# A change to a kernel

A Trainium2 kernel in raw Bass. Each change is traced through the code before it is run; then its result is given, and at the end why.

## The inputs

From the reference program:

~~~python
D_MODEL = 1024
BATCH = 1
SEQ = 512
DEPTH = 2
GRID_W = 64
CTX_LEN = 256
HEAD_DIM = 64
GROUP_W = D_MODEL // 4
N_HEADS = GROUP_W // HEAD_DIM
N_KV_HEADS = N_HEADS // 2
GQ = N_HEADS // N_KV_HEADS
KV_W = N_KV_HEADS * HEAD_DIM
IN_W = 5 * GROUP_W + 2 * (GROUP_W + 2 * KV_W)
SHORT_CONV = 3
CONF_CONV = 31
WINDOW = 128
Q_BLOCK = 128
N_EXPERTS = 16
EXPERT_FF = D_MODEL
CAPACITY_FACTOR = 2
ROPE_THETA = 10000.0
EPS = 1e-6
DEPTH_2 = 1
GDN_HEADS = 4
GDN_HEAD_DIM = 128
GDN_WIDTH = GDN_HEADS * GDN_HEAD_DIM
CONV_WIDTH = 4
CHUNK = 64
SWA_HEADS = 8
SWA_HEAD_DIM = 64
SWA_WIDTH = SWA_HEADS * SWA_HEAD_DIM
DILATED_CONFIGS = ((128, 1), (512, 4), (2048, 16))
BAND_BLOCK = 128
MIX_WIDTH = GDN_WIDTH + SWA_WIDTH
IN_SIZES = (3 * GDN_WIDTH, GDN_WIDTH, GDN_HEADS, GDN_HEADS, SWA_WIDTH, SWA_WIDTH, SWA_WIDTH)
IN_COLS = sum(IN_SIZES)
IN_SPLITS = tuple(int(c) for c in np.cumsum(IN_SIZES)[:-1])
D_FF = 2816
FFN_CONV_WIDTH = 3
RMS_EPS = 1e-6
L2_EPS = 1e-6
def setup_inputs(seed=0):
    out = dict(first_inputs(seed))
    for name, value in second_inputs(seed + 1).items():
        if name != "x":
            out[name + "_2"] = value
    return out
def setup_inputs(seed=0):
    import zlib
    import numpy as np
    out = dict(_drawn_inputs(seed))
    spreads = {}
    factors = {'ada_b': 2.932,
     'norm1_g': 6.313,
     'norm2_g': 6.537,
     'conv_b_b': 64.0,
     'conv_ln_g': 200.0,
     'conv_ln_b': 200.0,
     'sink': 8.0,
     'q_norm_g': 57.565,
     'k_norm_g': 179.969,
     'final_g': 4.461,
     'ln1_2': 3.564,
     'gdn_norm_2': 6.349,
     'ln2_2': 11.122,
     'ln_f_2': 21.485}
    for name, (base, spread) in spreads.items():
        noise = np.random.default_rng([zlib.crc32(name.encode()), seed]).standard_normal(out[name].shape)
        drawn = base * np.exp(spread * noise) if base else spread * noise
        out[name] = __import__('jax').numpy.asarray(drawn.astype(out[name].dtype))
    for name, factor in factors.items():
        out[name] = (out[name] * factor).astype(out[name].dtype)
    return out
~~~

## The kernel

This version passes the check below. Parts that the changes do not touch are left out, as marked.

~~~python
import numpy as np
import concourse.bass as bass
from concourse import mybir
from contextlib import ExitStack
F32 = mybir.dt.float32
F32R = mybir.dt.float32r
U32 = mybir.dt.uint32
ALU = mybir.AluOpType
ACT = mybir.ActivationFunctionType
AX = mybir.AxisListType
D = 1024
NRING = 3
# ... lines 13 to 21 left out
V_LN1, V_LN2, V_CQ, V_FC = V_L + 2 * V_LN, V_L + 2 * V_LN + 8, V_L + 2 * V_LN + 16, V_L + 2 * V_LN + 64
NVEC = V_FC + 66
R_GDN, R_SINK, R_QK = 0, 128, 136
# ... lines 25 to 30 stand in the diff
        self.sem, self.n, self.at, self.sure = sem, 0, {}, False
    def __call__(self, *names):
        self.n += 1
        for name in names:
            name = name if isinstance(name, tuple) else (name,)
            assert self.at.get(name, self.n) == self.n, name
            self.at[name] = self.n
        return 1
    def __getitem__(self, name):
        name = name if isinstance(name, tuple) else (name,)
        return self.at[name] if self.sure else self.at.get(name, 1)
# ... lines 42 to 49 left out
class Ring:
    def __init__(self, slots, freed):
        self.slots, self.freed, self.i = slots, freed, -1
    def take(self, *free):
        self.i += 1
        k, before = self.slots[self.i % len(self.slots)], {}
# ... lines 56 to 59 left out
        return k, [(done.sem, n) for done, n in before.items()]
# ... lines 61 to 69 left out
def weight_steps():
    loads, steps, laid = [], [], {}
    def add(name, lead, row, nk, col, w, mode):
        if mode == "f":
            halves = [(0, 8, c, min(256, w - c)) for c in range(0, w, 256)]
        else:
            halves = [(k, min(4, nk - k), 0, w) for k in range(0, nk, 4)]
        for k0, nj, c0, cw in halves:
            ld = dict(name=name, lead=lead, row=row + 128 * k0, col=col + c0, nj=nj, cw=cw, at=laid.get(name, 0),
                      steps=[], slots=(0, 1, 2))
            laid[name] = ld["at"] + 128 * nj * cw
            loads.append(ld)
            if mode == "raw":
                parts = [(None, k0, nj, 0)]
            elif mode == "f":
                parts = [((slice(0, 8), slice(c, min(c + 128, cw))), 0, 8, c0 + c) for c in range(0, cw, 128)]
            else:
                parts = [((slice(j, j + 2), slice(0, cw)), k0 + j, 2, 0) for j in range(0, nj, 2)]
            for part, kk, n, cc in parts:
                st = dict(i=len(steps), load=len(loads) - 1, raw=mode == "raw", part=part, k0=kk, n=n, c0=cc)
                ld["steps"].append(st)
                steps.append(st)
# ... lines 92 to 95 left out
    for l in range(2):
        first, start = len(loads), len(steps)
        for c0, cw in ((768, 512), (0, 512), (512, 256)):
# ... lines 99 to 108 left out
        for e in range(17):
# ... lines 110 to 116 left out
            if e == 0:
                wide = len(loads) - (4 if l else 5)
        if l == 1:
            for ld in loads[first + 1:wide]:
                ld["slots"] = (0, 1, 2, 3)
        for ld in loads[wide:]:
            ld["slots"] = (7, 8, 9, 4, 5, 6, 10, 0, 1, 2, 3) if l else (4, 5, 6, 8, 3, 12, 13, 9, 11, 1, 2, 0)
        for ld in loads[wide - (4 if l else 3):]:
            ld["expert"] = True
        if l == 0:
            last = len(loads)
            ada(1, LATE)
            for ld in loads[last:]:
# ... lines 130 to 136 stand in the diff
    add("w_in2", (), 0, 8, 1536, 512, "k")
    third, mix = len(loads), len(steps)
    for half in (0, 512):
        for k0 in (512, 0) if half == 0 else (0, 512):
            add("w_out2", (), k0, 4, half, 512, "k")
    for r0, r1 in FFN:
        for c0 in range(r0, r1, 512):
            for wt in ("w_gate2", "w_up2"):
                add(wt, (), 0, 8, c0, min(512, r1 - c0), "f")
        for half in (0, 512):
            add("w_down2", (), r0, (r1 - r0) // 128, half, 512, "k")
    for ld in loads[third:]:
        ld["slots"] = (0, 1, 2, 3)
    for st in steps[mix:mix + LOOK + 1]:
# ... lines 151 to 154 left out
    for ld in loads:
# ... lines 156 to 159 left out
        ld.update(slot=k, n=count[k], before=last.get(k), after=split if k in (4, 5, 6, 10) else None)
# ... lines 161 to 165 left out
        for st in ld["steps"]:
# ... lines 167 to 173 left out
    next(ld for ld in loads if ld["slot"] == NRING)["rows"] = True
    next(ld for ld in loads if ld["slot"] == NRING and ld["lead"][0])["sums"] = True
    next(ld for ld in loads[third:] if ld["slot"] == NRING)["scratch"] = True
# ... lines 177 to 198 left out
def attention_plan(l, need_ctx):
    T = 6
    items = [(m, t, h) for m in range(2) for t in range(T if need_ctx else 4) for h in (0, 2, 1, 3)]
    parts = [0, 1] if need_ctx else [0]
    units = [(0, u) for u in range(4, 12)] + [(1, u) for u in EARLY] if need_ctx else []
    plan, keys, now = [], [], [0]
# ... lines 205 to 316 left out
def experts_plan(need_ctx):
    T = 6 if need_ctx else 4
    plan, late, work = [], [], []
# ... lines 320 to 431 left out
def second_plan():
    plan = []
    later = [("col", n, c) for n in ("qb", "kb") for c in range(4)] + [("tok", n, k) for n in ("vb", "z") for k in (0, 2, 4, 6)]
    units = (4, 5, 6, 7, 0, 1, 2, 3)
    for k, piece in enumerate(later):
        if 0 < k <= 8:
            plan.append(("sum", k - 1, units[k - 1]))
        if k < 8:
            plan.append(("square", k, units[k], units[k - 2]))
        plan.append(piece)
# ... lines 442 to 448 stand in the diff
            plan += [("turn", k - 5, 4), ("values", k - 5)]
        if k == 9:
            plan.append(("eg",))
# ... lines 452 to 482 left out
        while chunks and k >= starts[chunks[0]]:
            plan.append(chunks.pop(0))
    assert not chunks
# ... lines 486 to 492 stand in the diff
        def sem(name):
            return es.enter_context(nc.semaphore(name))
# ... lines 495 to 497 left out
        RT_W = sb("ROUTER", 128, 2, 8, 32)
        X = sb("X", 128, 6, D)
        RING = sb("RING", 128, NRING, 2048)
        with nc.sbuf_tensor("WHL", [128, 2, NQ, 1024], F32R) as WHL:
            WH, WL = WHL[:, 0, :, :], WHL[:, 1, :, :]
# ... lines 503 to 506 left out
        SM = sb("SM", 128, 512)
# ... lines 508 to 513 left out
        with nc.sbuf_tensor("AS", [128, 15360], F32R) as AS:
# ... lines 515 to 529 left out
        rows_in, mask_in, bias_in = sem("rows_in"), sem("mask_in"), [sem(f"bias_in{i}") for i in range(2)]
        weights_in = [sem(f"weights_in{i}") for i in range(NRING + 11)]
        P, A, V, G = Done(pe), Done(act), Done(dve), Done(pool)
        N_CONSTS = 16 * 3
        def ar(off, *dims):
            return shaped(AR, off, dims)
        def rf(off, *dims):
            return shaped(RF, off, dims)
        def asp(off, *dims):
            return shaped(AS, off, dims)
# ... lines 540 to 546 stand in the diff
            return weights_at[ld["name"]][ld["at"]:ld["at"] + 128 * n].rearrange("(p n) -> p n", n=n)
        def landing(ld):
            if ld["slot"] < NRING:
# ... lines 550 to 554 left out
            else:
                b = (rf(8192, 2048), rf(10240, 2048), ar(4096, 2048), rf(6144, 2048), ar(2048, 2048),
                     *(X[:, t:t + 2, :].rearrange("p a b -> p (a b)") for t in (0, 2)))[ld["slot"] - NRING - 4]
            return b[:, 0:ld["nj"] * ld["cw"]]
        def load_buffer(ld):
            return landing(ld).rearrange("p (j n) -> p j n", j=ld["nj"])
        def halves(st):
            nj, cw = st["n"], st["part"][1].stop - st["part"][1].start
            h, lo = WH[:, st["q"], 0:nj * cw], WL[:, st["q"], 0:nj * cw]
            return h.rearrange("p (j n) -> p j n", j=nj), lo.rearrange("p (j n) -> p j n", j=nj)
        where = {}
        def held(*key):
            k = where.get(key, (0,))
            return PS[:, 512 * k[0]:512 * k[-1] + 512]
# ... lines 569 to 628 left out
        GX, GC = ar(0, 1024), ar(1024, 1024)[0:64, :]
# ... lines 630 to 632 left out
        CD, CE = [rf(8704, 512), rf(9216, 512)], [rf(9728, 512), ar(10688, 512)]
        HTH2, HTL2 = rr(0, 8, 512), rr(4096, 8, 512)
        XG, HN2, JUNK = ar(0, 4, 1024), ar(4096, 4, 1024), [ar(8192 + 1024 * t, 1024) for t in range(4)]
        KTOK, VTOK = ar(0, 4, 4, 128), ar(2048, 4, 4, 128)
        C = ar(4096, 12, 512)
# ... lines 638 to 646 stand in the diff
        BIAS = [ar(14336, 512), ar(14848, 512)]
        UU, TT_, AT, AQ = rf(0, 4, 512), rf(2048, 4, 512), rf(4096, 4, 512), rf(6144, 4, 512)
        WS = [XS[:, 512 * i:512 * i + 512] for i in range(4)]
        CMS = [CON[:, C_ROPE:C_ROPE + 512], TM0, TM1, ROW[:, R_QK:R_QK + 512]]
        AZ, RESET = TM0[0:4, :], TM1[0:4, :]
        SQ = [CMS[0], CMS[3]]
        BC, GCC, EG, KDC = (SM[:, 16 * i:16 * i + 16] for i in (8, 9, 10, 11))
        DL = SM[:, 192:208].rearrange("p (h t) -> p h t", t=4)
        RW, NWT = ar(8192, 4, 4, 128), ar(6144, 4, 512)
        ST, VNS, OS = AT[:, 0, :], [AT[:, 1, :], AT[:, 2, :]], [AT[:, 3, :], CMS[0]]
        YAT = rf(2048, 4, 512)
        YH2 = [asp(512 * j, 512) for j in range(4)] + [rr(8192 + 512 * j, 512) for j in range(4)]
# ... lines 659 to 670 left out
        def sync(e):
# ... lines 672 to 675 left out
            for ld in loads:
                if "consts" in ld:
                    e.dma_start(CON[:, C_MP:NCONST], consts[:, C_MP:NCONST]).then_inc(consts_in, 16)
                    e.dma_start(ROW[:, :], rows.to_broadcast([128, NROW])).then_inc(consts_in, 16)
                    e.dma_start(SM[0:4, 500:502], heads).then_inc(consts_in, 16)
                if "router" in ld:
                    for l in range(2):
                        e.dma_start(RT_W[:, l, :, :], router[l].rearrange("(j p) e -> p j e", p=128)).then_inc(router_in, 16)
# ... lines 684 to 699 left out
                if ld["before"] is not None:
                    for st in ld["before"]["steps"]:
                        if st["raw"]:
                            e.wait_ge(pe, P["w", st["i"]])
                        elif st["pool"]:
                            e.wait_ge(pool, G["lo", st["i"]])
                        else:
                            e.wait_ge(dve, V["lo", st["i"]])
# ... lines 708 to 723 left out
        def tensor(e):
            todo, freed = iter(steps), {}
            every = Ring([(i,) for i in range(8)], freed)
            def bank(ring, key, *free):
                k, before = ring.take(*free)
                for s, n in before:
                    e.wait_ge(s, n)
                where[key] = k
                return held(*key)
            def weights():
# ... lines 734 to 738 left out
                if st["pool"]:
                    e.wait_ge(pool, G["lo", st["i"]])
                else:
                    e.wait_ge(dve, V["lo", st["i"]])
# ... lines 743 to 780 left out
            def project(l, need_ctx):
# ... lines 782 to 785 left out
                for f, s, t0, n in order:
                    if f not in got:
                        got[f] = weights()
                    st, h, lo = got[f]
# ... lines 790 to 808 left out
                for m in range(2):
                    for t in range(6):
                        where["pm", l, m, t] = None
                    for _ in range(4):
                        st, h, lo = weights()
# ... lines 814 to 840 left out
            def turn_keys(ring, l, m, t, need_ctx):
# ... lines 842 to 844 left out
                if m:
                    e.wait_ge(pool, G["rt", l, m, t])
# ... lines 847 to 857 left out
            def attend(l, need_ctx):
# ... lines 859 to 864 left out
                for what, *k in plans[l][0]:
# ... lines 866 to 920 left out
                    elif what == "values":
# ... lines 922 to 924 left out
                        at = [blocks_of(l, i - 1 + r, m, t) for r in range(2)]
# ... lines 926 to 946 left out
            def route(l, need_ctx):
                T = 6 if need_ctx else 4
# ... lines 949 to 1094 left out
            def columns(names, fresh=None, ring=every):
                for c, name in enumerate(names):
                    st, h, lo = weights()
# ... lines 1098 to 1154 left out
            def between():
                flow, rule = Ring([(i,) for i in range(4)], freed), Ring([(i,) for i in range(4, 8)], freed)
                mix_steps = {}
                for what, *k in plan2:
# ... lines 1159 to 1184 left out
                    elif what == "scalars":
                        o = bank(rule, ("scalars",), (V, ("scalars",)))
                        e.wait_ge(dve, V["g",])
                        turned(o, 4, [BR[:, z] for z in tiles4], ("br",))
                        turned(o[:, 16:32], 4, [GR[:, z] for z in tiles4], ("scalars",))
# ... lines 1190 to 1196 stand in the diff
                        for z in tiles4:
# ... lines 1198 to 1204 stand in the diff
                        for z in tiles4:
                            ins = e.matmul(o[:, z], C[:, 4 + h, z], C[:, h, z], start=True, stop=True)
                        ins.then_inc(pe, P(("kq", h)))
# ... lines 1208 to 1212 left out
                    elif what == "cm":
                        n, h = k
                        o = bank(rule, ("cm", n, h), (A, ("ws", n, h)))
                        e.wait_ge(pool, G["cm", n, h])
# ... lines 1217 to 1235 left out
                    elif what == "nw":
# ... lines 1237 to 1239 left out
                        e.wait_ge(pool, G["rw", 3])
# ... lines 1241 to 1257 left out
                    elif what == "out":
                        t, = k
                        z, vn = tiles4[t], VNS[t % 2]
                        if t < 3:
                            o = bank(rule, ("ds", t), (V, ("state", t)))
                            e.wait_ge(act, A["vnew", t])
                            e.wait_ge(pool, G["kdec", t])
# ... lines 1265 to 1291 left out
            for l in range(2):
# ... lines 1293 to 1300 left out
                if need_ctx:
                    for n, u in enumerate(LATE):
                        for q in range(2):
                            ada(every, 1, u, q)
                        if n:
                            ada(every, 1, LATE[n - 1], 3)
                    ada(every, 1, LATE[-1], 3)
# ... lines 1308 to 1320 stand in the diff
                for n in range(4 * (1 - half), 8 - 4 * half, 2):
                    turn = 4 * (1 - half)
                    tokens(every, ("mix2", half), V, 8, n, lambda j: YH2[(j + turn) % 8], lambda j: YL2[(j + turn) % 8])
            tokens(every, ("mix2", 1), V, 8, 4, lambda j: YH2[j], lambda j: YL2[j], 4, 2)
# ... lines 1325 to 1338 left out
        def scalar(e):
            todo = iter(ahead)
            def weights():
                for st in next(todo):
# ... lines 1343 to 1354 left out
                    e.activation(h, load_buffer(ld)[:, js, cs], ACT.Copy).then_inc(act, A(("hi", st["i"])))
            def ada(l, u, q):
                if q < 2:
                    weights()
                elif q == 2:
# ... lines 1360 to 1362 left out
                    e.activation(ROW4, held("ada", l, u), ACT.Copy).then_inc(act, A(("adarow", l, u)))
            def preload(fn, c):
                e.activation(SM[0:1, c:c + 1], CON[0:1, C_ONE:C_ONE + 1], fn)
            def square(dst, key, t, src, c):
                e.activation(dst, src[:, t, :], ACT.Square, accum_out=SM[:, c + t:c + t + 1]).then_inc(act, A(("ss", key, t)))
            def root(key, t, c):
                e.wait_ge(dve, V["ms", key, t])
                e.activation(SM[:, c + t:c + t + 1], SM[:, c + t:c + t + 1], ACT.Sqrt).then_inc(act, A(("rms", key, t)))
# ... lines 1371 to 1438 left out
            def roots(l, need_ctx):
# ... lines 1440 to 1443 left out
                e.activation(SM[:, 16:52], SM[:, 16:52], ACT.Sqrt).then_inc(act, A(("drms", l)))
# ... lines 1445 to 1458 left out
            def attend(l, need_ctx):
# ... lines 1460 to 1464 left out
                for what, *k in plans[l][0]:
# ... lines 1466 to 1481 left out
                    elif what == "halve":
                        z = slice(0, 768 if need_ctx else 512)
                        e.wait_ge(dve, V["gated", l, 1 if need_ctx else 0, 1])
                        for j in range(2):
                            e.activation(YHI[j][:, z], YT[:, j, z], ACT.Copy).then_inc(act, A(("yhi", l, j)))
# ... lines 1487 to 1505 left out
                    elif what == "flip":
# ... lines 1507 to 1512 left out
                        e.activation(ETB[i % 4][:, 0:n1], held("eT", l, i)[:, 0:n1], ACT.Copy).then_inc(act, A(("eT", l, i)))
# ... lines 1514 to 1526 left out
                    elif what == "values":
# ... lines 1528 to 1531 left out
                        e.activation(SHARE[i // 2 % 2], held("pv", l, i)[:, 128:256], ACT.Copy).then_inc(act, A(("pv", l, i)))
                A.at["attended", l] = A.n
            def mix_out(l):
                z = slice(0, 512 if l else 768)
                e.wait_ge(dve, V["attended", l])
                for j in range(2, 8):
                    src = YT[:, j, z] if j < 4 else YT2[:, j - 4, z]
                    e.activation(YHI[j][:, z], src, ACT.Copy).then_inc(act, A(("yhi", l, j)))
# ... lines 1540 to 1545 left out
            def route(l, need_ctx):
                T = 6 if need_ctx else 4
# ... lines 1548 to 1555 left out
                e.activation(PARTS[:, 0:512], held("parts", l, 0), ACT.Copy).then_inc(act, A(("parts", l, 0)))
# ... lines 1557 to 1560 left out
            def experts(l, need_ctx):
                T, n_ = (6, 96) if need_ctx else (4, 64)
                for what, *k in plans[l][1]:
# ... lines 1564 to 1583 left out
                    elif what == "low2":
# ... lines 1585 to 1587 left out
                        e.activation(CU[n % 2][0:32, :], CT[n % 2][32:64, :], ACT.Copy).then_inc(act, A(("low2", l, n)))
# ... lines 1589 to 1604 left out
                    elif what == "result":
# ... lines 1606 to 1616 left out
                        elif stage == 1:
                            e.wait_ge(dve, V["downB", l, ex, half])
                            e.activation(CE[i % 2][0:32, :], CD[i % 2][32:64, :], ACT.Copy).then_inc(act, A(("dn2", l, i)))
# ... lines 1620 to 1633 left out
                    elif what == "route":
# ... lines 1635 to 1639 left out
                        e.activation(st[:, 0:512], held("route", l, g, 0), ACT.Copy).then_inc(act, A(("route", l, g, 0)))
# ... lines 1641 to 1661 left out
            def attend2(i):
# ... lines 1663 to 1684 left out
                if 0 <= i - 4 < n_items:
                    h, qt = heads2[i - 4]
                    if h % 2 and qt == 3:
                        e.wait_ge(pe, P["ybT", h // 2])
                        e.activation(YBT[:, h // 2, :], held("ybT", h // 2), ACT.Copy).then_inc(act, A(("ybT", h // 2)))
            def between():
                for what, *k in plan2:
                    if what == "col":
# ... lines 1693 to 1695 left out
                        e.activation((QB if name == "qb" else KB)[:, c, :], held(name, c), ACT.Copy).then_inc(act, A((name, c)))
                    elif what == "tok":
                        name, n = k
                        weights()
                        for t in range(4 if n == 6 else 0):
                            e.wait_ge(pe, P[name, t])
                            if name == "vb":
                                e.activation(VB[:, t, :], held(name, t), ACT.Copy).then_inc(act, A((name, t)))
# ... lines 1704 to 1716 left out
                    elif what == "turn":
                        t, f0 = k
                        e.wait_ge(pe, P["tok", t, f0])
# ... lines 1720 to 1725 stand in the diff
                    elif what == "decay":
                        h, = k
                        e.wait_ge(dve, V["dec", h])
                        e.activation(WS[h], WS[h], ACT.Exp).then_inc(act, A(("dec", h)))
                        e.wait_ge(pe, P["gb", h])
                        e.activation(CMS[h], held("gb", h), ACT.Exp).then_inc(act, A(("egb", h)))
                    elif what == "kdc":
                        e.activation(KDC, KDC, ACT.Exp).then_inc(act, A(("kdc",)))
                    elif what == "first":
                        h, = k
                        e.wait_ge(pe, P["u0T", h])
                        e.activation(TT_[:, h, :], held("u0T", h), ACT.Copy).then_inc(act, A(("u0T", h)))
                    elif what == "cm":
# ... lines 1739 to 1742 left out
                        e.activation(WS[h], held("cm", n, h), ACT.Copy).then_inc(act, A(("ws", n, h)))
                    elif what == "nw":
                        h, = k
                        e.wait_ge(pe, P["nw", h])
                        e.activation(NWT[:, h, :], held("nw", h), ACT.Copy, scale=-1.0).then_inc(act, A(("nw", h)))
                    elif what == "vnew":
# ... lines 1749 to 1752 left out
                        e.activation(VNS[t % 2], held("vnew", t), ACT.Copy).then_inc(act, A(("vnew", t)))
# ... lines 1754 to 1769 left out
                    elif what == "y2":
# ... lines 1771 to 1776 left out
                        e.activation(YH2[j], YAT[:, j, :] if j < 4 else YBT[:, j - 4, :], ACT.Copy).then_inc(act, A(("y2", j)))
# ... lines 1778 to 1792 left out
            for l in range(2):
                need_ctx = l == 0
                T = 6 if need_ctx else 4
# ... lines 1796 to 1808 left out
                if l:
                    e.wait_ge(pe, P["logits", 1])
                    e.dma_start(FG, frow[0:1, :].to_broadcast([128, D])).then_inc(rows_in, 16)
# ... lines 1812 to 1817 left out
            for half, c in enumerate((28, 0)):
                z = slice(512 * half, 512 * half + 512)
                for t in range(4):
                    e.wait_ge(dve, V["sent", 1, 7, t, half])
                    e.activation(HN2[:, t, z], X[:, t, z], ACT.Square, accum_out=SM[:, c + t:c + t + 1]
# ... lines 1823 to 1825 left out
            for t in range(4):
                e.wait_ge(pool, G["xg", t])
                square(JUNK[t], "2b", t, XG, 16)
                if t:
                    root("2b", t - 1, 20)
                else:
# ... lines 1832 to 1844 stand in the diff
            e.activation(AZ, AZ, ACT.Exp, scale=-1.0).then_inc(act, A(("gexp",)))
            e.wait_ge(dve, V["gone"])
            e.activation(AZ, AZ, ACT.Ln).then_inc(act, A(("gln",)))
            e.activation(SM[0:4, 502:503], SM[0:4, 500:501], ACT.Exp).then_inc(act, A(("alog",)))
# ... lines 1849 to 1854 left out
            e.dma_start(VECY, frow[1:2, :].to_broadcast([128, D])).then_inc(rows_in, 16)
# ... lines 1856 to 1858 left out
            for part, r0, pairs in ffn_plan():
# ... lines 1860 to 1864 left out
                for n, (f, fl) in enumerate(pairs):
# ... lines 1866 to 1869 left out
                    e.activation(GH[:, fl, :], GS[(slot + n) % 6], ACT.Copy).then_inc(act, A(("gh", f)))
# ... lines 1871 to 1877 left out
        def vector(e):
            todo = iter(ahead)
            def weights():
                for st in next(todo):
                    if st["raw"] or st["pool"]:
                        continue
                    h, lo = halves(st)
                    js, cs = st["part"]
                    e.wait_ge(act, A["hi", st["i"]])
                    e.tensor_tensor(lo, load_buffer(loads[st["load"]])[:, js, cs], h.bitcast(F32), ALU.subtract
                                    ).then_inc(dve, V(("lo", st["i"])))
# ... lines 1889 to 1906 left out
            def mean_square(key, t, c=0):
                e.wait_ge(act, A["ss", key, t])
                e.tensor_scalar(SM[:, 6 + t:7 + t], SM[:, t:t + 1], 1.0 / D, EPS, ALU.mult, ALU.add).then_inc(dve, V(("ms", key, t)))
# ... lines 1910 to 1939 left out
            def project(l, need_ctx):
# ... lines 1941 to 1944 left out
                def convolve_some():
                    for s, tap in pieces[:each]:
# ... lines 1947 to 1955 left out
                        else:
                            j, i = tap
                            d, w = j - 15, vb + V_CB + 2 * j + i
                            lo, hi = max(0, -d), min(n, n - d)
# ... lines 1960 to 2018 left out
            def mean_heads(l, need_ctx):
# ... lines 2020 to 2022 left out
                e.tensor_scalar(SM[:, 16:52], SM[:, 16:52], 1.0 / 64, EPS, ALU.mult, ALU.add).then_inc(dve, V(("dms", l)))
# ... lines 2024 to 2079 left out
            def attend(l, need_ctx):
# ... lines 2081 to 2084 left out
                for what, *k in plans[l][0]:
# ... lines 2086 to 2091 left out
                    elif what == "inverse":
                        e.wait_ge(act, A["drms", l])
                        e.reciprocal(SM[:, 16:52], SM[:, 16:52]).then_inc(dve, V(("rinv", l)))
# ... lines 2095 to 2196 left out
            def route(l, need_ctx):
                T = 6 if need_ctx else 4
# ... lines 2199 to 2218 left out
                e.tensor_tensor(a3, l3, mxb, ALU.subtract).then_inc(dve, V(("centred", l)))
# ... lines 2220 to 2243 left out
                for s, t0, n in streams(l)[:2 if need_ctx else 1]:
                    e.wait_ge(pe, P["posT", l, s])
                    e.tensor_copy(ar(6240 + 16 * t0, 16 * n), held("posT", l, s)[:, 0:16 * n]).then_inc(dve, V(("pos", l, s)))
# ... lines 2247 to 2389 left out
            def split2(hi, lo, name, vcol):
                for j in range(8):
                    e.wait_ge(act, A[name, j])
                    e.scalar_tensor_tensor(lo[:, j, :], held(name, j), VEC[:, vcol + j:vcol + j + 1],
                                           hi[:, j, :].bitcast(F32), ALU.mult, ALU.subtract).then_inc(dve, V((name, j)))
# ... lines 2395 to 2422 left out
            def between():
                idb = IDN.unsqueeze(1).to_broadcast([128, 4, 128])
                m0 = CON[:, C_LEV:C_LEV + 128].unsqueeze(1).to_broadcast([128, 4, 128])
                for what, *k in plan2:
# ... lines 2427 to 2440 left out
                    elif what == "unit":
                        i, f = k
                        wk = WS[i % 2]
                        e.wait_ge(act, A["norm2", f])
                        e.reciprocal(wk, wk).then_inc(dve, V())
# ... lines 2446 to 2451 stand in the diff
                    elif what == "decay":
                        h, = k
                        gb = held("gb", h)
                        e.wait_ge(pe, P["gb", h])
                        e.wait_ge(dve, V.n)
                        for t, z in enumerate(tiles4):
                            gc = GCC[:, 4 * t + h:4 * t + h + 1]
                            e.tensor_scalar(WS[h][:, z], gb[:, z], gc, 0.0, ALU.subtract, ALU.min).then_inc(dve, V())
                            names = [("dec", h)] if t == 3 else []
                            e.tensor_tensor(KDC[:, 4 * t + h:4 * t + h + 1], gb[:, 128 * t + 127:128 * t + 128], gc, ALU.subtract
                                            ).then_inc(dve, V(*names))
                    elif what == "head":
# ... lines 2464 to 2466 left out
                        e.wait_ge(pool, G["causal", h])
                        e.tensor_tensor(AT[:, h, :], held("kk", h), WS[h], ALU.mult).then_inc(dve, V(("kkd", h)))
                        e.wait_ge(dve, V.n)
                        e.wait_ge(pe, P["bb", h])
                        e.tensor_tensor(AT[:, h, :], held("bb", h), AT[:, h, :], ALU.mult).then_inc(dve, V(("at", h)))
# ... lines 2472 to 2547 left out
            for l in range(2):
                need_ctx = l == 0
                T = 6 if need_ctx else 4
# ... lines 2551 to 2566 left out
            def norm_scale(t):
# ... lines 2568 to 2571 left out
                e.tensor_scalar(rr_, r2, SM[:, 6 + t:7 + t], None, ALU.mult).then_inc(dve, V())
# ... lines 2573 to 2580 left out
            for t in range(4):
# ... lines 2582 to 2584 left out
                else:
                    e.wait_ge(act, A["rms", "2a", 3])
                    e.reciprocal(SM[:, 6:10], SM[:, 6:10]).then_inc(dve, V())
                e.wait_ge(act, A["ss", "2b", t])
                e.wait_ge(dve, V.n)
                e.tensor_scalar(r2, SM[:, 16 + t:17 + t], r, r, ALU.mult, ALU.mult).then_inc(dve, V())
                e.wait_ge(dve, V.n)
                e.tensor_scalar(r2, r2, 1.0 / D, EPS, ALU.mult, ALU.add).then_inc(dve, V(("ms", "2b", t)))
# ... lines 2593 to 2595 left out
            split2(HTH2, HTL2, "xT", V_LN1)
            for t in range(4):
                e.wait_ge(dve, V["hn", "2b", t])
                e.tensor_scalar(X[:, t, :], XG[:, t, :], SM[:, 6 + t:7 + t], None, ALU.mult).then_inc(dve, V())
            for f in range(12):
                weights()
# ... lines 2602 to 2609 stand in the diff
            e.wait_ge(dve, V.n)
            e.scalar_tensor_tensor(GR, GR, 0.0, AZ, ALU.max, ALU.add).then_inc(dve, V())
            e.tensor_scalar(SM[0:4, 502:503], SM[0:4, 502:503], -1.0, None, ALU.mult).then_inc(dve, V())
            e.wait_ge(dve, V.n)
            e.tensor_scalar(GR, GR, SM[0:4, 502:503], None, ALU.mult).then_inc(dve, V())
            e.wait_ge(mask_in, 32)
            e.wait_ge(dve, V.n)
            e.tensor_tensor_scan(GR, RESET, GR, 0.0, ALU.mult, ALU.add).then_inc(dve, V(("g",)))
# ... lines 2618 to 2622 left out
            for part, r0, pairs in ffn_plan():
# ... lines 2624 to 2629 left out
                for n, (f, fl) in enumerate(pairs):
# ... lines 2631 to 2636 left out
                    e.tensor_tensor(GL[:, fl, :], g_, GH[:, fl, :].bitcast(F32), ALU.subtract).then_inc(dve, V(("gl", f)))
# ... lines 2638 to 2642 left out
        def gpsimd(e):
            todo = iter(ahead)
            def weights(n=1):
                for _ in range(n):
                    for st in next(todo):
                        if st["raw"] or not st["pool"]:
                            continue
                        h, lo = halves(st)
                        js, cs = st["part"]
                        e.wait_ge(act, A["hi", st["i"]])
                        e.tensor_tensor(lo, load_buffer(loads[st["load"]])[:, js, cs], h.bitcast(F32), ALU.subtract
                                        ).then_inc(pool, G(("lo", st["i"])))
            def turn(l, t, need_ctx):
# ... lines 2656 to 2662 left out
                e.tensor_tensor(sv, sv, SSD[:, t, h0:6].unsqueeze(2).to_broadcast([128, 6 - h0, 64]), ALU.mult
                                ).then_inc(pool, G())
                e.wait_ge(pool, G.n)
                e.tensor_tensor(src, src, ROW[:, R_QK + 384 * l + 64 * h0:R_QK + 384 * l + 384], ALU.mult
                                ).then_inc(pool, G())
                e.wait_ge(pool, G.n)
                if t < 4:
                    co = C_ROPE + 128 * t
                    cos = CON[:, co:co + 64].unsqueeze(1).to_broadcast([128, 6, 64])
                    e.tensor_tensor(T1.rearrange("p (h d) -> p h d", d=64), sv, cos, ALU.mult).then_inc(pool, G())
# ... lines 2673 to 2675 left out
                    for b_ in range(2):
                        for a_ in range(2):
                            sn = n5[:, a_, b_, :].unsqueeze(1).to_broadcast([128, 6, 16])
                            e.tensor_tensor(o5[:, :, a_, b_, :], s5[:, :, a_, 1 - b_, :], sn, ALU.mult).then_inc(pool, G())
                e.wait_ge(pool, G.n)
                if t < 4:
# ... lines 2682 to 2684 left out
                    e.tensor_tensor(qo, q1, q2, ALU.add).then_inc(pool, G())
                    e.tensor_tensor(rt[:, 256:384], T1[:, 256:384], T2[:, 256:384], ALU.add
                                    ).then_inc(pool, G(("rt", l, 1, t)))
                    return
                if h0 == 0:
                    q1 = src[:, 0:256].rearrange("p (k g d) -> p k g d", k=2, g=2)
                    qo = rt[:, 0:256].rearrange("p (g k d) -> p k g d", k=2, g=2)
                    e.tensor_copy(qo, q1).then_inc(pool, G())
                e.tensor_copy(rt[:, 256:384], QKV[:, t, 768:896]).then_inc(pool, G(("rt", l, 1, t)))
            weights(8)
            for l in range(2):
# ... lines 2696 to 2703 left out
                for half in range(2):
                    weights(4)
                    for t in range(0, nt, 1 + half):
                        z = slice(512 * half, 512 * half + 512)
                        e.wait_ge(dve, V["mix", l, half, t])
                        e.tensor_tensor(X[:, t, z], X[:, t, z], TMPB[(half * nt + t) % 4], ALU.add
                                        ).then_inc(pool, G(("x", l, half, t)))
# ... lines 2711 to 2737 left out
            for half in range(2):
                z = slice(512 * half, 512 * half + 512)
                for t in range(4):
# ... lines 2741 to 2746 stand in the diff
                return v.rearrange("p (t h) -> p t h", h=4)[:, t, :].unsqueeze(2).to_broadcast([128, 4, 128])
            for what, *k in plan2:
                if what in ("col", "tok", "early"):
                    weights()
                elif what == "values":
# ... lines 2752 to 2754 left out
                    e.tensor_tensor(VTOK[:, t, :, :], VTOK[:, t, :, :], by_token(BC, t), ALU.mult).then_inc(pool, G())
                elif what == "keys":
                    t, = k
                    e.wait_ge(act, A["tok", t, 4])
                    e.tensor_tensor(RW[:, t, :, :], KTOK[:, t, :, :], by_token(BC, t), ALU.mult).then_inc(pool, G())
                    e.wait_ge(pool, G.n)
                    e.wait_ge(act, A["eg",])
                    e.tensor_tensor(RW[:, t, :, :], RW[:, t, :, :], by_token(EG, t), ALU.mult).then_inc(pool, G(("rw", t)))
                elif what == "kdec":
                    t, = k
                    e.wait_ge(act, A["kdc",])
                    e.tensor_tensor(KTOK[:, t, :, :], KTOK[:, t, :, :], by_token(KDC, t), ALU.mult).then_inc(pool, G(("kdec", t)))
                elif what == "causal":
# ... lines 2768 to 2770 left out
                    e.tensor_tensor(d3, d3, cau, ALU.mult).then_inc(pool, G(("causal", h)))
                elif what == "mask":
# ... lines 2773 to 2778 left out
                    e.tensor_tensor(CMS[h].rearrange("p (t i) -> p t i", i=128),
                                    AT[:, h, :].rearrange("p (t i) -> p t i", i=128), mk, ALU.mult
                                    ).then_inc(pool, G(("cm", n, h)))
# ... lines 2782 to 2802 left out
def tables():
# ... lines 2804 to 2817 left out
    ang = np.concatenate([a_r, a_r, a_c, a_c], -1).astype(f)
    cos, sin = np.cos(ang).astype(f), np.sin(ang).astype(f)
    sgn = np.concatenate([-np.ones(16), np.ones(16)] * 2).astype(f)
# ... lines 2821 to 2823 left out
    for s in range(7):
        b = 1 << s
        m = (q // (2 * b) == k // (2 * b)) & ((k // b) % 2 == 1) & ((q // b) % 2 == 0)
# ... lines 2827 to 2835 stand in the diff
        dist = 128 * (3 - b) + q - k
        cnt = np.zeros((128, 128))
        for window, dil in ((128, 1), (512, 4), (2048, 16)):
            cnt += (dist >= 0) & (dist % dil == 0) & (dist <= window)
        for h in range(8):
            s = 2.0 ** -(h + 1.0)
# ... lines 2842 to 2849 stand in the diff
    return out
def kernel(**inputs):
    import concourse.bacc as _bacc
    from concourse.bass_utils import run_bass_kernel_spmd as _run
    g = {n: np.asarray(a) for n, a in inputs.items()}
    def col(a):
        return np.reshape(a, (-1, 128)).T
# ... lines 2857 to 2861 left out
    rows = [g["gdn_norm_2"][0], g["sink"][0], g["sink"][1]]
    for l in range(2):
        rows += [g["q_norm_g"][l]] * 4 + [g["k_norm_g"][l]] * 2
# ... lines 2865 to 2874 stand in the diff
        "vecs": np.concatenate(cols, 1), "rows": np.concatenate(rows)[None, :],
        "frow": np.stack([g["final_g"], g["ln_f_2"]]),
        "heads": np.stack([g["a_log_2"][0], g["dt_bias_2"][0]], 1),
        "consts": con, "hconst": hc, "bias": bias,
# ... lines 2879 to 2885 stand in the diff
    feeds, args = {}, []
    for n, a in arrays.items():
        a = np.ascontiguousarray(a)
        feeds[f"in_{n}_dram"] = a
        args.append(nc.dram_tensor(f"in_{n}_dram", a.shape, mybir.dt.from_np(a.dtype), kind="ExternalInput").ap())
    args.append(nc.dram_tensor("out_0_dram", (512, D), F32, kind="ExternalOutput").ap())
    program(nc, *args)
    r = _run(nc, [feeds], core_ids=[0])
    return r.results[0]["out_0_dram"].reshape(1, 512, D)
~~~

## The check

Each version is built for the chip and then run in the instruction-level simulator with its race detector on. The run must end, and the outputs must be finite and agree with the reference within bounds. A version can fail by a data race, a semaphore race, a deadlock, NaN or inf, wrong values, a read of memory that it has not written, or a refusal by the build. The simulator fills memory that was never written with NaN and refuses most reads of bytes that still belong to an earlier tile.

## Change 1, to the kernel above

~~~diff
--- before.py
+++ after.py
@@ -25,6 +25,7 @@
 NROW = R_QK + 768
 C_ID, C_ONE, C_MP, C_MN, C_IOTA, C_ROPE, C_LEV, C_CAU = 0, 128, 256, 384, 512, 576, 1088, 1984
 C_TOK = 2112
+BG_W = 36
 NCONST = C_TOK + 6
 class Done:
     def __init__(self, sem):
@@ -130,7 +131,7 @@
                 ld["slots"] = (1, 2, 8, 4, 5, 6)
     for c0 in (0, 512, 1024):
         add("w_in2", (), 0, 8, c0, 512, "f")
-    add("w_in2", (), 0, 8, 2048, 8, "f")
+    add("w_bg2", (), 0, 8, 0, BG_W, "f")
     for c0 in (2056, 2568):
         add("w_in2", (), 0, 8, c0, 512, "f")
     add("w_in2", (), 0, 8, 3080, 512, "k")
@@ -442,7 +443,7 @@
         if 0 < k <= 8:
             plan.append(("unit", k - 1, units[k - 1]))
         if k == 3:
-            plan.append(("scalars",))
+            plan += [("scalars",), ("rowhalves",)]
         if 1 <= k <= 4:
             plan.append(("turn", k - 1, 8))
         if 5 <= k <= 8:
@@ -486,7 +487,7 @@
     plan += [("y2", 4), ("y2", 5), ("y2", 6), ("y2", 7), ("out", 3), ("early",), ("flip", 2), ("mix", 0, 0), ("gate", 3), ("mix", 0, 1), ("mix", 0, 2), ("flip", 3), ("mix", 0, 3)]
     return plan + [("mix", 2, t) for t in range(4)] + [("y2", j) for j in range(4)]
 def program(nc, vecs, rows, frow, heads, consts, hconst, bias, x, ctxt, ada_w, w_in, w_out, router,
-            w_gate, w_up, w_down, w_in2, w_out2, w_gate2, w_up2, w_down2, out):
+            w_gate, w_up, w_down, w_in2, w_bg2, w_out2, w_gate2, w_up2, w_down2, out):
     with ExitStack() as es:
         def sb(name, *shape):
             return es.enter_context(nc.sbuf_tensor(name, list(shape), F32))
@@ -540,7 +541,7 @@
         def rr(off, *dims):
             return shaped(RR, off, dims)
         loads, steps, ahead = weight_steps()
-        weights_at = dict(ada_w=ada_w, w_in=w_in, w_out=w_out, w_gate=w_gate, w_up=w_up, w_down=w_down, w_in2=w_in2,
+        weights_at = dict(ada_w=ada_w, w_in=w_in, w_out=w_out, w_gate=w_gate, w_up=w_up, w_down=w_down, w_in2=w_in2, w_bg2=w_bg2,
                           w_out2=w_out2, w_gate2=w_gate2, w_up2=w_up2, w_down2=w_down2)
         def in_dram(ld):
             n = ld["nj"] * ld["cw"]
@@ -638,9 +639,10 @@
         Z = ar(10240, 4, 512)
         VB = ar(12288, 4, 512)
         QB, KB = rf(8192, 4, 512), rf(10240, 4, 512)
-        HSEL = RT_W[0:4, :, :, :].rearrange("p a b c -> p (a b c)")
+        HSEL = RT_W[0:36, :, :, :].rearrange("p a b c -> p (a b c)")
         FG = VECY
         BR, GR = VECY[0:4, 0:512], VECY[0:4, 512:1024]
+        GSP, BSP, HSP = (asp(o, 512)[0:36, :] for o in (10240, 10752, 11264))
         WF, XS = WIDE[:, :, :].rearrange("p a b -> p (a b)"), X[:, 4:6, :].rearrange("p a b -> p (a b)")
         EB2, ET2, SB2 = ([WF[:, 1024 * i + 512 * k:1024 * i + 512 * k + 512] for k in range(2)] for i in range(3))
         YH, YBT = shaped(WF, 3072, (4, 128)), shaped(WF, 3584, (4, 512))
@@ -1190,7 +1192,8 @@
                     elif what == "decay":
                         h, = k
                         o = bank(rule, ("gb", h), (A, ("egb", h)))
-                        e.matmul(o, HSEL[:, 128 * h:128 * h + 128], GR, start=True, stop=True).then_inc(pe, P(("gb", h)))
+                        e.wait_ge(dve, V["gsp",])
+                        e.matmul(o, HSP[:, 128 * h:128 * h + 128], GSP, start=True, stop=True).then_inc(pe, P(("gb", h)))
                     elif what == "head":
                         h, = k
                         o = bank(rule, ("kk", h), (V, ("kkd", h)))
@@ -1198,7 +1201,8 @@
                             ins = e.matmul(o[:, z], C[:, 4 + h, z], C[:, 4 + h, z], start=True, stop=True)
                         ins.then_inc(pe, P(("kk", h)))
                         o = bank(rule, ("bb", h), (V, ("at", h)))
-                        e.matmul(o, HSEL[:, 128 * h:128 * h + 128], BR, start=True, stop=True).then_inc(pe, P(("bb", h)))
+                        e.wait_ge(dve, V["bsp",])
+                        e.matmul(o, HSP[:, 128 * h:128 * h + 128], BSP, start=True, stop=True).then_inc(pe, P(("bb", h)))
                     elif what == "query":
                         h, = k
                         o = bank(rule, ("kq", h), (V, ("aq", h)))
@@ -1308,13 +1312,11 @@
             turn_tiles(HN2, "2b", lambda j: ("xT", j), lambda j: (V, ("xT", j)))
             columns([(V, ("qkvc", f)) for f in range(12)], "xT")
             st, h, lo = weights()
-            for i in range(2):
-                o = bank(every, ("bg", i), (A, ("beta",)) if i == 0 else (V, ("graw",)))
-                for j in range(8):
-                    for n, (w, x_) in enumerate(((h, HTH2), (h, HTL2), (lo, HTH2))):
-                        ins = e.matmul(o[0:4, :], w[:, j, 4 * i:4 * i + 4], x_[:, j, :], start=j == n == 0,
-                                       stop=j == 7 and n == 2)
-                ins.then_inc(pe, P(*([("w", st["i"]), ("bg", 1)] if i else [("bg", 0)])))
+            o = bank(every, ("bg",), (A, ("beta",)), (V, ("graw",)))
+            for j in range(8):
+                for n, (w, x_) in enumerate(((h, HTH2), (h, HTL2), (lo, HTH2))):
+                    ins = e.matmul(o[0:BG_W, :], w[:, j, :], x_[:, j, :], start=j == n == 0, stop=j == 7 and n == 2)
+            ins.then_inc(pe, P(("w", st["i"]), ("bg",)))
             between()
             e.wait_ge(dve, V["y2", 3])
             for half in range(2):
@@ -1720,6 +1722,13 @@
                         e.activation((KTOK if f0 == 4 else VTOK)[:, t, :, :],
                                      held("tok", t, f0).rearrange("p (a b) -> p a b", b=128), ACT.Copy
                                      ).then_inc(act, A(("tok", t, f0)))
+                    elif what == "rowhalves":
+                        e.wait_ge(mask_in, 32)
+                        e.wait_ge(pool, G["spare",])
+                        e.activation(HSP, HSEL, ACT.Copy).then_inc(act, A(("hsp",)))
+                        e.activation(BSP[0:4, :], BR, ACT.Copy).then_inc(act, A(("bhi",)))
+                        e.wait_ge(dve, V["g",])
+                        e.activation(GSP[0:4, :], GR, ACT.Copy).then_inc(act, A(("ghi",)))
                     elif what == "eg":
                         e.wait_ge(dve, V["scalars"])
                         e.activation(EG, GCC, ACT.Exp).then_inc(act, A(("eg",)))
@@ -1832,13 +1841,13 @@
                     root("2a", 3, 6)
             root("2b", 3, 20)
             e.dma_start(HSEL, hconst[:, 0:512]).then_inc(mask_in, 16)
-            e.dma_start(RESET, hconst[:, 512:1024]).then_inc(mask_in, 16)
+            e.dma_start(RESET, hconst[0:4, 512:1024]).then_inc(mask_in, 16)
             split2(HTH2, "xT", V_LN1)
             preload(ACT.Silu, 504)
             columns([("qkvc", f) for f in range(12)], silu_conv)
             weights()
-            e.wait_ge(pe, P["bg", 0])
-            e.activation(BR, held("bg", 0)[0:4, :], ACT.Sigmoid).then_inc(act, A(("beta",)))
+            e.wait_ge(pe, P["bg",])
+            e.activation(BR, held("bg")[0:4, :], ACT.Sigmoid).then_inc(act, A(("beta",)))
             e.wait_ge(dve, V["graw"])
             e.activation(AZ, GR, ACT.Abs).then_inc(act, A(("gabs",)))
             e.wait_ge(act, A.n)
@@ -2446,6 +2455,11 @@
                         e.wait_ge(dve, V.n)
                         e.scalar_tensor_tensor(C[:, f, :], wk, 128 ** -0.5 if f < 4 else 1.0, C[:, f, :], ALU.mult, ALU.mult
                                                ).then_inc(dve, V(("unit", f)))
+                    elif what == "rowhalves":
+                        e.wait_ge(act, A["bhi",])
+                        e.tensor_tensor(BSP[32:36, :], BR, BSP[0:4, :].bitcast(F32), ALU.subtract).then_inc(dve, V(("bsp",)))
+                        e.wait_ge(act, A["ghi",])
+                        e.tensor_tensor(GSP[32:36, :], GR, GSP[0:4, :].bitcast(F32), ALU.subtract).then_inc(dve, V(("gsp",)))
                     elif what == "scalars":
                         e.wait_ge(pe, P["scalars"])
                         e.tensor_copy(SM[:, 128:160], held("scalars")[:, 0:32]).then_inc(dve, V(("scalars",)))
@@ -2602,8 +2616,8 @@
                 e.wait_ge(pe, P["qkvc", f])
                 convolve(C[:, f, :], ("qkvc", f), 4, lambda j: VEC[:, V_CQ + 12 * j + f:V_CQ + 12 * j + f + 1])
             weights()
-            e.wait_ge(pe, P["bg", 1])
-            e.tensor_scalar(GR, held("bg", 1)[0:4, :], SM[0:4, 501:502], None, ALU.add).then_inc(dve, V(("graw",)))
+            e.wait_ge(pe, P["bg",])
+            e.tensor_scalar(GR, held("bg")[32:36, :], SM[0:4, 501:502], None, ALU.add).then_inc(dve, V(("graw",)))
             e.wait_ge(act, A["gexp",])
             e.tensor_scalar(AZ, AZ, 1.0, None, ALU.add).then_inc(dve, V(("gone",)))
             e.wait_ge(act, A["alog",])
@@ -2741,6 +2755,7 @@
                     e.wait_ge(dve, V["sent", 1, 7, t, half])
                     e.tensor_tensor(XG[:, t, z], X[:, t, z], FG[:, z], ALU.mult).then_inc(pool, G(*[("xg", t)] * half))
             e.wait_ge(dve, V["hn", "2b", 3])
+            e.memset(ar(10240, 1024)[0:36, :], 0.0).then_inc(pool, G(("spare",)))
             weights(2 + 12 + 1)
             cau = CON[:, C_CAU:C_CAU + 128].unsqueeze(1).to_broadcast([128, 4, 128])
             def by_token(v, t):
@@ -2827,9 +2842,9 @@
         con[:, C_LEV + 128 * s:C_LEV + 128 * s + 128] = m
     con[:, C_CAU:C_CAU + 128] = k >= q
     con[:, C_TOK:C_TOK + 6] = i[:, None] + 128 * np.arange(6)
-    hc = np.zeros((4, 1024), f)
+    hc = np.zeros((36, 1024), f)
     for h in range(4):
-        hc[h, 128 * h:128 * h + 128] = 1.0
+        hc[h, 128 * h:128 * h + 128] = hc[32 + h, 128 * h:128 * h + 128] = 1.0
     hc[:, 512:1024] = (np.arange(512) % 128 != 0)
     bias = np.zeros((8, 128, 512), f)
     for b in range(4):
@@ -2842,8 +2857,11 @@
             bias[h, :, 128 * b:128 * b + 128] = np.where(cnt > 0, 8.0 * (np.log(np.maximum(cnt, 1)) - s * dist), NEG)
     return con, hc, bias
 def as_loaded(weights):
-    out = {name: np.empty(a.size, np.float32) for name, a in weights.items()}
-    for ld in weight_steps()[0]:
+    loads, size = weight_steps()[0], {}
+    for ld in loads:
+        size[ld["name"]] = ld["at"] + 128 * ld["nj"] * ld["cw"]
+    out = {name: np.empty(size[name], np.float32) for name in weights}
+    for ld in loads:
         nj, cw, name = ld["nj"], ld["cw"], ld["name"]
         block = weights[name][ld["lead"]][ld["row"]:ld["row"] + 128 * nj, ld["col"]:ld["col"] + cw]
         out[name][ld["at"]:ld["at"] + 128 * nj * cw] = block.reshape(nj, 128, cw).transpose(1, 0, 2).reshape(-1)
@@ -2865,10 +2883,12 @@
     by_half = [np.arange(64) + 64 * h for h in (0, 2, 1, 3)]
     by_half = np.concatenate([np.arange(512)] + [512 + 256 * m + hr for m in range(2) for hr in by_half])
     con, hc, bias = tables()
+    bg = np.zeros((D, BG_W), np.float32)
+    bg[:, 0:4], bg[:, 32:36] = g["w_in_2"][0][:, 2048:2052], g["w_in_2"][0][:, 2052:2056]
     laid = as_loaded({
         "ada_w": g["ada_w"], "w_in": g["w_in"], "w_out": g["w_out"][:, by_half, :],
         "w_gate": g["w_gate"], "w_up": g["w_up"], "w_down": g["w_down"],
-        "w_in2": g["w_in_2"][0], "w_out2": g["w_out_2"][0], "w_gate2": g["w_gate_2"][0],
+        "w_in2": g["w_in_2"][0], "w_bg2": bg, "w_out2": g["w_out_2"][0], "w_gate2": g["w_gate_2"][0],
         "w_up2": g["w_up_2"][0], "w_down2": g["w_down_2"][0],
     })
     arrays = {
@@ -2879,7 +2899,7 @@
         "x": g["x"][0], "ctxt": g["ctx"][0], "ada_w": laid["ada_w"], "w_in": laid["w_in"], "w_out": laid["w_out"],
         "router": np.pad(g["router_w"], ((0, 0), (0, 0), (0, 16))),
         "w_gate": laid["w_gate"], "w_up": laid["w_up"], "w_down": laid["w_down"],
-        "w_in2": laid["w_in2"], "w_out2": laid["w_out2"], "w_gate2": laid["w_gate2"], "w_up2": laid["w_up2"],
+        "w_in2": laid["w_in2"], "w_bg2": laid["w_bg2"], "w_out2": laid["w_out2"], "w_gate2": laid["w_gate2"], "w_up2": laid["w_up2"],
         "w_down2": laid["w_down2"],
     }
     nc = _bacc.Bacc("TRN2", target_bir_lowering=False, num_devices=1)
~~~

### Trace

1. The diff, hunk by hunk.
 - `BG_W = 36`; the load of 8 columns of `w_in2` becomes `w_bg2`, 36 wide.
 - The plan gains `("rowhalves",)` after `("scalars",)` at k == 3.
 - `program`, `weights_at`, `as_loaded` and `arrays` gain `w_bg2`.
 - `HSEL` grows to 36 partitions of `RT_W`; `GSP, BSP, HSP` are `asp` columns 10240, 10752 and 11264, 512 wide, 36 partitions.
 - PE `decay` and `head` read `HSP`/`GSP`/`BSP` and wait for `gsp`/`bsp`.
 - The two `bg` banks become one, `o[0:36]`.
 - ACT writes `HSP`, `BSP[0:4]`, `GSP[0:4]`; DVE writes rows 32:36; ACT and DVE read `held("bg")`.
 - Pool zeroes `ar(10240, 1024)[0:36, :]` and signals `spare`.
 - `hc` has 36 rows; `RESET` loads rows 0:4.

2. The weight load. For w = 36 in mode "f", `halves` is one entry (0, 8, 0, 36), and `parts` is one step with `slice(0, 36)`, n = 8. So `WH` takes 8 × 36 = 288 of its 1024 columns. There was one step before and there is one now, so `weights(2 + 12 + 1)` on Pool and the single `weights()` on ACT, DVE and PE still match. `laid` gives `at` = 0 and size 128·8·36 = 36864 = 1024·36. `lead` is `()`, so `weights[name][()]` is the whole array. `arrays` puts `w_bg2` between `w_in2` and `w_out2`, the order of the signature. `w_in2` is now packed without the eight columns, and `size` follows the last load's end. Host and device read the same `at`.

3. The merged projection. Columns 0:4 hold source columns 2048:2052 and 32:36 hold 2052:2056; the old loop used 0:4 and 4:8 of the same eight. The 24 matmuls (8 j × 3) write partitions 0:36 of one bank, the first with `start`, the last with `stop`. Beta lands in 0:4 and g in 32:36. Key spelling agrees: `P(("w", st["i"]), ("bg",))`, `P["bg",]`, `held("bg")`.

4. Can ACT and DVE collide on this bank? ACT reads `held("bg")[0:4, :]` while DVE may read `held("bg")[32:36, :]`. The Trainium skill's PSUM page counts a collision per bank and 32-partition quadrant, and reports different quadrants of one bank running clean. Partitions 0:4 are quadrant 0 and 32:36 are quadrant 1. Both wait for the last matmul, and the bank is handed on only after both `beta` and `graw`. No conflict.

5. Operands. DVE reads PSUM from partition 32 with an SBUF scalar at partition 0 and writes `GR` at 0; the kernel also moves 32:64 to 0:32 on ACT. In `rowhalves`, DVE's two SBUF inputs `BR` and `BSP[0:4]` both start in quadrant 0, so the two-quadrant hang of the skill's VectorE page does not arise. The output starts at 32. Pool touches SBUF only.

6. Are all 36 contraction rows defined? `HSP` is written whole from `HSEL`, whose DMA fills 36 rows; rows 4:32 are zero. `BSP` and `GSP` rows 0:4 come from ACT, 32:36 from DVE, and 4:32 from the memset, whose 1024 columns cover 10240 to 11264, exactly both tensors if `ar` and `asp` are two views of one buffer. The allocation line of `AR` is left out; `AS` has 15360 columns and `ar(14848, 512)` ends at 15360, which fits that. The sum is 1·hi + 1·lo, a two-part value, close to full precision.

7. Semaphores of the new chain. Pool waits `V["hn", "2b", 3]`, then memsets. Earlier users of those columns are `JUNK[2]` and `JUNK[3]`, written by ACT squares. DVE waits `A["ss", "2b", t]` for them before that norm, so they are complete. ACT waits `mask_in` 32 (both DMAs) and `G["spare",]`, then issues hsp, bhi and, after `V["g",]`, ghi. DVE waits bhi and ghi, which follow hsp in the count of A. So PE's waits on `bsp` and `gsp` cover `HSP` too, though nothing names `hsp`.

8. A cycle? `g` is produced before DVE enters `between`, `spare` before Pool enters its plan loop, and bhi follows `beta` on ACT itself. DVE's `rowhalves` waits on ACT entries at the same plan place. PE's new waits occur only in later plan entries. No cycle closes on printed lines.

9. `HSEL` overwrites 36 rows of `RT_W`. ACT issues that DMA after `e.wait_ge(pe, P["logits", 1])`, the last router use printed. `GR` and `BR` in `VECY` are later replaced by the `frow` DMA; PE's gb follows gsp, and ACT's `egb` follows gb, so the new readers are done first.

10. Who else owns columns 10240 to 12288? `Z = ar(10240, 4, 512)`, so `Z[:, 0]` is `GSP`, `Z[:, 1]` is `BSP`, `Z[:, 2]` is `HSP`. Does Z arrive before the last `gb` or `bb` matmul? The z pieces are k = 12 to 15, and the ACT loop runs `range(4 if n == 6 else 0)`, thus at k = 15 after `P["z", t]`. If every `decay` and `head` precedes that piece, PE's in-order completion makes `P["z", t]` cover the reads. `WS` and `SQ` are busy until k = 8, so decay falls after that. `AT = rf(4096, ...)` lies where `HTL2` j = 0..3 lies if `rf` and `rr` share memory, which allows heads 0 and 1 from k = 12 and heads 2 and 3 from k = 13. A legal window exists, but it is narrow.

11. The plan lines that place `decay` and `head`, and the ACT branch that writes `Z`, are left out. The printed lines neither show a head after the z piece nor exclude one.

12. Weighing: the weight layout, key names, row definitions, bank use and ordering all close. The riskiest access is PE's read of `BSP` and `HSP` inside `Z`. The line `e.wait_ge(pe, P[name, t])` before Z is filled closes it if the heads come earlier; a head later than that would fail the check. No printed line proves a fault, so the forecast is a pass with that reservation.

Verdict before the run: it passes the check (chance of passing: 60 in 100).

### Result

The version read memory that it had not written, or went out of bounds.

~~~text
RuntimeError: Attempt to read data for sbuf tensor AS (id: 21) accessed memory that's potentially conflicting with
  - AR (line 493, 
~~~

## Trying a fix

The message, cut after `AR (line 493,`, refuses a read through `AS` of bytes that `AR` owns. The change added `e.memset(ar(10240, 1024)[0:36, :], 0.0)`. ACT later writes rows 0:4 of `GSP` and `BSP` through `asp`, and DVE rows 32:36; rows 4:32 are not written through `asp` between the memset and the matmuls. PE's `gb` and `bb` matmuls contract over all 36 rows, so they meet 28 rows still belonging to `AR`. The memset's choice of view set this off. A repair can define those rows through `AS`, before the halves. `HSEL` holds zeros in rows 4:32, so copying it whole into both tensors on ACT supplies them, with the F32R output that `HSP` already uses; an F32R memset would be a form not printed elsewhere.

~~~diff
--- before.py
+++ after.py
@@ -1725,6 +1725,8 @@
                     elif what == "rowhalves":
                         e.wait_ge(mask_in, 32)
-                        e.wait_ge(pool, G["spare",])
                         e.activation(HSP, HSEL, ACT.Copy).then_inc(act, A(("hsp",)))
+                        e.activation(BSP, HSEL, ACT.Copy).then_inc(act, A())
+                        e.activation(GSP, HSEL, ACT.Copy).then_inc(act, A())
+                        e.wait_ge(act, A.n)
                         e.activation(BSP[0:4, :], BR, ACT.Copy).then_inc(act, A(("bhi",)))
                         e.wait_ge(dve, V["g",])
@@ -2756,5 +2758,4 @@
                     e.tensor_tensor(XG[:, t, z], X[:, t, z], FG[:, z], ALU.mult).then_inc(pool, G(*[("xg", t)] * half))
             e.wait_ge(dve, V["hn", "2b", 3])
-            e.memset(ar(10240, 1024)[0:36, :], 0.0).then_inc(pool, G(("spare",)))
             weights(2 + 12 + 1)
             cau = CON[:, C_CAU:C_CAU + 128].unsqueeze(1).to_broadcast([128, 4, 128])
~~~

All 36 rows of the three operands are now written through `AS`. The wait on `A.n` orders the full copies before rows 0:4, and `bhi` and `ghi` order them before DVE's rows 32:36. Dropping `spare` is safe on printed lines: ACT has waited for `graw`, which follows the last norm on DVE. The remaining risk is that left-out plan lines place a head after `Z` is filled, which would give a data race or the same message. A pass is likelier than not. Chance of passing: 73 in 100.

The patched version passed the check.

The run confirms that `GSP` and `BSP` need all their rows written through `AS`. The patched version was not run on a chip. It quiets the check: the matmuls read the same zeros as before. It gives up Pool's memset and `spare` for two more 512-column ACT copies and a wait on `A.n`. That wait and the removal of `spare` were not tested alone, so neither is proven needed or safe separately.

## Why change 1 failed

The deciding rule, from the check's text and the message, is that for most reads the bytes must be last written under the name that reads them, even where two names cover the same bytes. `HSP` was exempt, since ACT writes its 36 rows whole under `AS`. Before the change the matmuls read `HSEL`, `GR` and `BR` over 4 rows, with no padding to fill.

On a chip (not run) the zeros would be there: `G["spare",]` orders the memset before ACT's copies, and bhi, ghi, `bsp` and `gsp` order the matmuls after. Only the checker objects.

The trace in hindsight. Step 6 went wrong: the memset covers both tensors "if `ar` and `asp` are two views of one buffer". It counted bytes and took shared memory to be enough, without checking under which name rows 4:32 are written. The printed lines showed it: `with nc.sbuf_tensor("AS", ...)` makes a tensor of its own, and the check refuses bytes that still belong to an earlier tile.

Step 12 was therefore wrong that the row definitions close and that no printed line proves a fault. It named PE's read of `BSP` and `HSP` as the riskiest access, but for another reason, the later overwrite by `Z`. The patched version keeps the same `Z` overlap; its run raised no fault there, though that settles nothing about a chip.

Step 7's list of earlier users is incomplete, since `CE[1]` is `ar(10688, 512)`, and of the two `JUNK` buffers that it names the memset's 1024 columns meet `JUNK[2]` alone; neither point bears on this fault. The counts in steps 2 and 3 (288 columns, 36864 elements, 24 matmuls) hold.

To carry over. When a change pads an operand and fills the padding through another tensor name over the same bytes, check, row by row, that every row an instruction reads was last written under the name it reads by.
